# A change to a kernel

A Trainium2 kernel in Tile for eight cores. Each change is traced through the code before it is run; then its result is given, and at the end why.

## The inputs

From the reference program:

~~~python
D_MODEL = 1024
BATCH = 1
SEQ = 1024
DEPTH = 1
D_MIX = D_MODEL
GDN_HEADS = 4
GDN_HEAD_DIM = 128
GDN_WIDTH = GDN_HEADS * GDN_HEAD_DIM
POOL_WINDOWS = (2, 4, 8, 16)
POOL_GROUPS = len(POOL_WINDOWS)
POOL_WIDTH = D_MIX - GDN_WIDTH
POOL_GROUP_DIM = POOL_WIDTH // POOL_GROUPS
CONV_K = 4
CHUNK = 64
D_FF = ((8 * D_MODEL // 3 + 255) // 256) * 256
D_IN = 4 * GDN_WIDTH + 2 * GDN_HEADS + POOL_WIDTH
N_MOD = 9
EPS = 1e-6
kernel_name = "hybrid_gdn_pool_macaron_adaln"
_drawn_inputs = setup_float32
def setup_float32(seed: int = 0) -> dict:
    key = jax.random.key(0)
    ks = jax.random.split(key, 24)
    f32 = jnp.float32
    L, D = DEPTH, D_MODEL
    def nrm(k, shape, scale):
        return jax.random.normal(k, shape, f32) * scale
    def gain(k, shape):
        return 1.0 + 0.02 * jax.random.normal(k, shape, f32)
    dt = jnp.exp(jax.random.uniform(ks[11], (L, GDN_HEADS), f32, np.log(1e-3), np.log(1e-1)))
    return {
        "x": nrm(ks[0], (BATCH, SEQ, D), 1.0),
        "c": nrm(ks[1], (BATCH, D), 1.0),
        "w_ada": nrm(ks[2], (L, D, N_MOD * D), 0.5 * D ** -0.5),
        "b_ada": nrm(ks[3], (L, N_MOD * D), 0.01),
        "norm_ffn1": gain(ks[4], (L, D)),
        "ffn1_gate": nrm(ks[5], (L, D, D_FF), D ** -0.5),
        "ffn1_up": nrm(ks[6], (L, D, D_FF), D ** -0.5),
        "ffn1_down": nrm(ks[7], (L, D_FF, D), D_FF ** -0.5),
        "norm_mix": gain(ks[8], (L, D)),
        "w_in": nrm(ks[9], (L, D, D_IN), D ** -0.5),
        "conv_w": nrm(ks[10], (L, CONV_K, 3 * GDN_WIDTH), CONV_K ** -0.5),
        "a_log": jnp.log(jax.random.uniform(ks[12], (L, GDN_HEADS), f32, 1.0, 16.0)),
        "dt_bias": dt + jnp.log(-jnp.expm1(-dt)),
        "gdn_norm": gain(ks[13], (L, GDN_HEAD_DIM)),
        "pool_w": nrm(ks[14], (L, POOL_GROUPS, POOL_GROUP_DIM, POOL_GROUP_DIM), POOL_GROUP_DIM ** -0.5),
        "pool_scale": gain(ks[15], (L, POOL_WIDTH)),
        "w_out": nrm(ks[16], (L, D_MIX, D), D_MIX ** -0.5),
        "norm_ffn2": gain(ks[17], (L, D)),
        "ffn2_gate": nrm(ks[18], (L, D, D_FF), D ** -0.5),
        "ffn2_up": nrm(ks[19], (L, D, D_FF), D ** -0.5),
        "ffn2_down": nrm(ks[20], (L, D_FF, D), D_FF ** -0.5),
        "final_norm": gain(ks[21], (D,)),
    }
def setup_float32(seed=0):
    import zlib
    import numpy as np
    out = dict(_drawn_inputs(seed))
    spreads = {}
    factors = {'b_ada': 5.518,
     'norm_ffn1': 8.0,
     'norm_mix': 8.0,
     'a_log': 2.745,
     'gdn_norm': 38.744,
     'pool_scale': 28.714,
     'norm_ffn2': 40.699,
     'final_norm': 7.84}
    for name, (base, spread) in spreads.items():
        noise = np.random.default_rng([zlib.crc32(name.encode()), seed]).standard_normal(out[name].shape)
        drawn = base * np.exp(spread * noise) if base else spread * noise
        out[name] = __import__('jax').numpy.asarray(drawn.astype(out[name].dtype))
    for name, factor in factors.items():
        out[name] = (out[name] * factor).astype(out[name].dtype)
    return out
def setup_inputs():
    return {k: jnp.asarray(v).astype(jnp.bfloat16) for k, v in setup_float32(0).items()}
~~~

## The kernel

This version passes the check below. Parts that the changes do not touch are left out, as marked.

~~~python
import math
import concourse.bass as bass
from concourse import mybir
from concourse.libnrt import PhysicalAddress, get_dma_mask_from_physical, logical_to_physical_core_id
BF = mybir.dt.bfloat16
F32 = mybir.dt.float32
I32 = mybir.dt.int32
AF = mybir.ActivationFunctionType
ALU = mybir.AluOpType
AX = mybir.AxisListType
GROUPS = [list(range(8))]
ALL = ("core_a", "core_b", "hbm")
# ... lines 13 to 18 stand in the diff
KSTEPS = [[(3 * r + c, r) for r in range(7)] + ([(21, 7)] if c == 2 else []) for c in range(3)]
def input_shard_spec():
    return {"w_ada": (None, ALL, None), "c": (None, ALL)}
def kernel(tc, ins, outs):
    nc = tc.nc
    pid = nc.partition_id()
    with (
        tc.sbuf_pool(name="const", bufs=1) as cp,
        tc.sbuf_pool(name="big", bufs=1) as bp,
        tc.sbuf_pool(name="arena_w", bufs=1) as aw,
        tc.sbuf_pool(name="arena_p", bufs=1) as ap,
        tc.sbuf_pool(name="work", bufs=2) as wp,
# ... lines 31 to 33 left out
    ):
        _body(tc, nc, pid, ins, outs, cp, bp, aw, ap, wp, op, pp, pq)
def _body(tc, nc, pid, ins, outs, cp, bp, aw, ap, wp, op, pp, pq):
    def bank(name, dtype=F32):
        return pp.tile([128, 512 if dtype == F32 else 1024], dtype, tag="bank", name=name)
    def bank2(name, dtype=F32):
        return pq.tile([128, 512 if dtype == F32 else 1024], dtype, tag="bank2", name=name)
    def H(t, h):
        return t[:, h * 128:(h + 1) * 128]
    def pv(t, n):
        return t.rearrange("p (h t) -> p h t", h=n)
    def W(name, shape, dtype, offset):
        return aw.tile(shape, dtype, name=name, offset=offset)
    def P(name, shape, dtype, offset):
        return ap.tile(shape, dtype, name=name, offset=offset)
    def exchange(out, in_, **kw):
        with tc.collective(replica_groups=GROUPS, shared_outs=[out], sems=1) as cc:
            (recv,) = cc.sems
            inc = cc.remote_dma_broadcast_einops(out, in_, remote_sem=recv, **kw)
            cc.wait_inc(recv, inc, acquire=[out])
    def dep(later, earlier, sync=True):
        tc.add_manual_dep(later.ins, earlier.ins.name, mybir.DependencyInfo(
            mybir.DependencyClass.Sync if sync else mybir.DependencyClass.NoSync, mybir.DependencyReason.DATA), reason="order")
    tab = {"load": None, "users": []}
    def table(name):
        ld = nc.scalar.preload_act_table_set(name)
        for ins_ in tab["users"]:
            dep(ld, ins_, False)
        tab["load"], tab["users"] = ld, []
    def act_t(*a, **kw):
        ins_ = nc.scalar.activation(*a, **kw)
        dep(ins_, tab["load"], False)
        tab["users"].append(ins_)
        return ins_
    loads = []
    def load(out, in_, lag=3):
        ins_ = nc.sync.dma_start(out=out, in_=in_)
        if lag and len(loads) >= lag:
            dep(ins_, loads[-lag])
        loads.append(ins_)
        return ins_
# ... lines 75 to 81 stand in the diff
    nc.sync.dma_start(out=wadaA[:, 0:2048], in_=ins["w_ada"][0, :, 0:2048])
    load(xt[:, 2], xv[:, 2])
    load(xt[:, 3], xv[:, 3], 0)
# ... lines 85 to 97 stand in the diff
    nc.sync.dma_start(out=rowb[8:16, :], in_=ins["norm_ffn2"][0].rearrange("(a p) -> a p", p=128))
    nc.sync.dma_start(out=rowb[16:20, :], in_=ins["pool_scale"][0].rearrange("(a p) -> a p", p=128))
# ... lines 100 to 106 stand in the diff
    load(u1[:, 4:8], uv1[:, 4:8, bass.ds(off, 384)])
    xo = P("xo", [128, 1024], BF, 40448)
    load(xo[:], ins["x"][0, bass.ds(pid * 128, 128), :])
    xh = P("xh", [HL, 1024], BF, 42496)
    nc.sync.dma_start(out=xh[:], in_=ins["x"][0, bass.ds(hoff, HL), :])
    alog = cp.tile([128, 4], BF, name="alog")
    nc.sync.dma_start(out=alog[:], in_=ins["a_log"][0].partition_broadcast(128))
    dtb = cp.tile([128, 4], BF, name="dtb")
    nc.sync.dma_start(out=dtb[:], in_=ins["dt_bias"][0].partition_broadcast(128))
    load(wadaA[:, 2048:3584], ins["w_ada"][0, :, 2048:3584])
    load(wadaA[:, 3584:5120], ins["w_ada"][0, :, 3584:5120])
    wd1 = bp.tile([128, 22, 1024], BF, name="wd1", tag="wd")
    wdv = ins["ffn1_down"][0].rearrange("(g p) d -> p g d", p=128)
    for g in range(0, 22, 2):
        load(wd1[:, g:g + 2], wdv[:, g:g + 2])
    pw = bp.tile([128, 4, 128], BF, name="pw")
    load(pw[:], ins["pool_w"][0].rearrange("g i o -> i g o"))
    fnb = bp.tile([128, 1024], BF, name="fnb")
# ... lines 125 to 131 left out
    ident = cp.tile([128, 128], BF, name="ident")
# ... lines 133 to 135 left out
    epst = cp.tile([128, 1], F32, name="epst")
# ... lines 137 to 151 left out
    vec = cp.tile([128, 101], F32, name="vec")
    def modpart(lo, hi, nm, wada, base):
        n = hi - lo
        ps = bank("ps_mod" + nm)
# ... lines 156 to 161 left out
        exchange(every[:], part[:], repeat="R p f -> S p R f")
        return every, cpy
    def modsum(lo, hi, every):
        i1 = nc.vector.tensor_reduce(modc[:, lo:hi], every[:].rearrange("p r f -> p f r"), axis=AX.X, op=ALU.add)
        nc.vector.tensor_tensor(modc[:, lo:hi], modc[:, lo:hi], vec[:, lo:hi], op=ALU.add)
        return i1
    sc = cp.tile([128, 3, 8], F32, name="sc")
    def scales(i, m, v):
        nc.vector.tensor_scalar(sc[:, i], modc[:, m * 8:m * 8 + 8], 1.0, None, op0=ALU.add)
        return nc.vector.tensor_tensor(sc[:, i], sc[:, i], vec[:, v:v + 8], op=ALU.mult)
    def warm(n, after=None, bk=None):
        ps = (bk or bank)("warm")
        mm = after
        for _ in range(n):
            m1 = nc.tensor.matmul(ps[:, 0:256], lhsT=ones[:], rhs=wsrc[:], start=True, stop=True)
            if mm is not None:
# ... lines 178 to 210 stand in the diff
                    dep(i1, last["a"], False)
            else:
                i1 = nc.vector.scalar_tensor_tensor(junk[:], xt[:, i], 1.0, xt[:, i], op0=ALU.mult, op1=ALU.mult,
# ... lines 214 to 226 stand in the diff
        for k in range(8):
            ps = bank2("ps_tr", BF)
            for i in range(4):
                nc.tensor.transpose(ps[:, i * 128:(i + 1) * 128], xt[:, hf * 4 + i, k * 128:(k + 1) * 128], ident[:])
            dst = hT[:, k, hf * 512:(hf + 1) * 512]
            if k in (1, 4, 7):
                last["a"] = nc.scalar.activation(dst, ps[:, 0:512], AF.Identity, scale=sc[:, 0, k:k + 1], bias=modc[:, k:k + 1])
            else:
                last["v"] = nc.vector.tensor_scalar(dst, ps[:, 0:512], sc[:, 0, k:k + 1], modc[:, k:k + 1],
                                                    op0=ALU.mult, op1=ALU.add)
    norm_half(0)
    lastv = last["v"]
    def gate_up(gt, ut, rhs, width, nm, place, recvs):
# ... lines 240 to 242 left out
        def gate(c, hf):
            pgs[c] = bank("ps_g%d" % c)
# ... lines 245 to 269 left out
        for c in range(3):
            recvs.append(place("rc%s%d" % (nm, c), [128, 8, width], BF, 16384 + (3 + c) * 16 * width))
        with tc.collective(replica_groups=GROUPS, shared_outs=[r_[:] for r_ in recvs], sems=3) as cc:
            sems = cc.sems
            incs = []
            for c in range(3):
                gate(c, 1)
                up(c, 1)
                incs.append(cc.remote_dma_broadcast_einops(recvs[c][:], acts[c][:], remote_sem=sems[c],
                                                           rearrange="R p S f -> S p R f"))
                if c == 1:
                    cc.wait_inc(sems[0], incs[0], acquire=[recvs[0][:]])
            cc.wait_inc(sems[1], incs[1], acquire=[recvs[1][:]])
            cc.wait_inc(sems[2], incs[2], acquire=[recvs[2][:]])
    rc1 = []
    ffn1 = gate_up(g1, u1, lambda k, hf: hT[:, k, hf * 512:(hf + 1) * 512], TE, "1", P, rc1)
# ... lines 286 to 291 stand in the diff
    table("silu_and_others")
    trif = W("trif", [128, 128], F32, 1600)
    nc.gpsimd.memset(trif[:], 1.0)
    nc.gpsimd.affine_select(out=trif[:], in_=trif[:], compare_op=ALU.is_ge, fill=0.0, base=0,
                            pattern=[[1, 128]], channel_multiplier=-1)
    tri = cp.tile([128, 128], BF, name="tri")
    dep(nc.vector.tensor_copy(tri[:], trif[:]), lastv, False)
# ... lines 299 to 302 left out
    maskt = cp.tile([128, 128], F32, name="maskt")
    nc.gpsimd.memset(maskt[:], 0.0)
    nc.gpsimd.affine_select(out=maskt[:], in_=maskt[:], compare_op=ALU.is_ge, fill=-1e30, base=0,
                            pattern=[[1, 128]], channel_multiplier=-1)
    ii = W("ii", [128, 128], I32, 0)
    nc.gpsimd.iota(ii[:], pattern=[[0, 128]], base=0, channel_multiplier=1)
    jj = W("jj", [128, 128], I32, 512)
# ... lines 310 to 329 left out
    for g in range(4):
# ... lines 331 to 335 left out
        nc.vector.tensor_scalar(head, head, -1.0 / w, None, op0=ALU.add)
        nc.vector.tensor_scalar(head, head, flagn[:], 1.0 / w, op0=ALU.mult, op1=ALU.add)
    win = W("win", [128, 8, 2568], BF, 0)
    winv = ins["w_in"][0].rearrange("(k p) f -> p k f", p=128)
    for lo_, hi_ in ((2048, 2304), (512, 768), (768, 1024), (1024, 1280), (1280, 1536), (0, 256), (256, 512),
                     (1536, 1792), (1792, 2048), (2304, 2568)):
        for k in (0, 4):
            load(win[:, k:k + 4, lo_:hi_], winv[:, k:k + 4, lo_:hi_])
    next(ffn1)
    xoT = op.tile([128, 8, TE], BF, name="xoT")
    hm = cp.tile([128, 2, 8], F32, name="hm")
    everyb, _ = modpart(16, 40, "b", wadaA, 0)
# ... lines 348 to 354 stand in the diff
    for q in range(2):
        ps = bank2("ps_xo", BF)
        for k in range(4):
            nc.tensor.transpose(ps[:, k * 128:(k + 1) * 128], xo[:, (4 * q + k) * 128:(4 * q + k + 1) * 128], ident[:])
        nc.vector.tensor_copy(xoT[:, 4 * q:4 * q + 4, HL:TE], ps[:, 0:512].rearrange("p (k t) -> p k t", t=128))
    ps = bank2("ps_xh", BF)
    for k in range(8):
        nc.tensor.transpose(ps[:, k * HL:(k + 1) * HL], xh[:, k * 128:(k + 1) * 128], ident[0:HL, 0:HL])
    nc.vector.tensor_copy(xoT[:, :, 0:HL], ps[:, 0:8 * HL].rearrange("p (k t) -> p k t", t=HL))
    next(ffn1, None)
    table("natural_log_exp_and_others")
    JB = [(0, 3), (3, 6), (6, 8)]
    dps = [bank("ps_d%d" % b) for b in range(3)]
    for c in range(2):
        for n, (g, r) in enumerate(KSTEPS[c]):
            for b, (j0, j1) in enumerate(JB):
                for j in range(j0, j1):
                    nc.tensor.matmul(dps[b][:, (j - j0) * TE:(j - j0 + 1) * TE],
# ... lines 373 to 384 left out
    def norm_T(xT, w, si, shift, out, nm):
        ps = bank("ps_n" + nm)
        for j0, j1 in JB:
            sq = wp.tile([128, 3 * TE], BF, name="sqn")
            nc.scalar.activation(sq[:, 0:(j1 - j0) * w], xT[:, j0:j1].rearrange("p j t -> p (j t)"), AF.Square)
            for j in range(j0, j1):
                mm = nc.tensor.matmul(ps[:, 0:w], lhsT=ones[:], rhs=sq[:, (j - j0) * w:(j - j0 + 1) * w], start=j == 0, stop=j == 7)
# ... lines 392 to 411 left out
    h2T = op.tile([128, 8, TE], BF, name="h2T")
# ... lines 413 to 442 left out
    ps = bank2("ps_ba")
# ... lines 444 to 463 left out
    def project(ch, bk, ev=None):
        ps = bk("ps_pj%d" % ch)
        for m in range(2):
            for k in range(8):
                nc.tensor.matmul(ps[:, m * PRE:(m + 1) * PRE], lhsT=win[:, k, (ch + m) * 128:(ch + m + 1) * 128],
                                 rhs=h2T[:, k, TE - PRE:TE], start=(m == 0 and k == 0), stop=(m == 1 and k == 7))
        src = ps[:, 0:2 * PRE].rearrange("p (m t) -> p m t", t=PRE)
        nc.vector.tensor_scalar(pre[:, ch:ch + 2, 0:4], src[:, :, 0:4], flag[:], None, op0=ALU.mult)
        (ev or nc.scalar.copy)(pre[:, ch:ch + 2, 4:PRE], src[:, :, 4:PRE])
    def conv(ch, bk, dst, n):
        ps = bk("ps_cv%d" % ch)
        for h in range(n):
            for t in range(4):
                nc.tensor.matmul(H(ps, h), lhsT=diag[:, t * 12 + ch + h], rhs=pre[:, ch + h, t + 1:t + 129],
                                 start=(h == 0 and t == 0), stop=(h == n - 1 and t == 3))
        th = wp.tile([128, 512], F32, name="ri")
        act_t(th[:, 0:n * 128], ps[:, 0:n * 128], AF.Tanh, scale=0.5)
        nc.vector.scalar_tensor_tensor(dst, th[:, 0:n * 128], 1.0, ps[:, 0:n * 128], op0=ALU.add, op1=ALU.mult)
    kS = P("kS", [128, 512], BF, 24672)
    qS = P("qS", [128, 512], BF, 25696)
# ... lines 484 to 488 left out
    ps = bank2("ps_gc")
# ... lines 490 to 493 left out
    tt = cp.tile([128, 12], F32, name="tt")
# ... lines 495 to 499 left out
    pgc = bank2("ps_gcb")
# ... lines 501 to 505 left out
    Lm = P("Lm", [128, 7, 512], BF, 30208)
# ... lines 507 to 511 left out
    DT, Dn, psG = [None, None], [None, None], [None, None]
    idb = ident[:].unsqueeze(1).to_broadcast([128, 2, 128])
    for p in range(2):
        sq = wp.tile([128, 256], BF, name="sqk")
        nc.scalar.activation(sq[:], kS[:, p * 256:(p + 1) * 256], AF.Square)
        psG[p] = bank("ps_G")
        for m in range(2):
            nc.tensor.matmul(H(psG[p], m), lhsT=H(kS, 2 * p + m), rhs=H(kS, 2 * p + m), start=m == 0, stop=False)
        for m in range(2):
            nc.tensor.matmul(psG[p][:, 256 + m:257 + m], lhsT=H(sq, m), rhs=ones[:, 0:1], start=False, stop=m == 1)
        dn = wp.tile([128, 256], F32, name="dn")
        for m in range(2):
            h = 2 * p + m
            nc.vector.scalar_tensor_tensor(H(dn, m), H(pgc, h), tt[:, h:h + 1], maskn[:], op0=ALU.subtract, op1=ALU.add)
        act_t(decn[:, p * 256:(p + 1) * 256], dn[:], AF.Exp, scale=-1.0)
    for p in range(2):
        h2 = slice(2 * p, 2 * p + 2)
        nc.vector.tensor_scalar(ssk[:, h2], psG[p][:, 256:258], 4.0 * EPS, None, op0=ALU.add)
        nc.vector.reciprocal(rk2[:, h2], ssk[:, h2])
        nc.vector.tensor_tensor(brk2[:, h2], rk2[:, h2], beta[:, h2], op=ALU.mult)
# ... lines 532 to 538 stand in the diff
        for m in range(2):
            nc.tensor.transpose(H(ps, m), H(Lm[:, 0], 2 * p + m), ident[:])
        Dn[p] = wp.tile([128, 256], BF, name="Dn%d" % p)
# ... lines 542 to 573 stand in the diff
        src = wadaB1[:, j * 128:(j + 1) * 128] if j < 16 else wadaB2[:, (j - 16) * 128:(j - 15) * 128]
        nc.tensor.matmul(ps[:, j:j + 1], lhsT=src, rhs=cs[:], start=True, stop=True)
    partc = cp.tile([128, n], F32, name="partc")
    nc.vector.tensor_copy(partc[:], ps[:, 0:n])
    everyc = cp.tile([128, 8, n], F32, name="everyc")
    exchange(everyc[:], partc[:], repeat="R p f -> S p R f")
    modsum(40, 72, everyc)
    scales(2, 7, 88)
    pT = P("pT", [128, 4, TE], F32, 27744)
    for q in range(2):
        ps = bank2("ps_p")
        for m in range(2):
            for k in range(8):
                col = 2056 + (2 * q + m) * 128
                nc.tensor.matmul(ps[:, m * TE:(m + 1) * TE], lhsT=win[:, k, col:col + 128],
                                 rhs=h2T[:, k, :], start=(m == 0 and k == 0), stop=(m == 1 and k == 7))
        nc.scalar.copy(pT[:, 2 * q:2 * q + 2, :], ps[:, 0:2 * TE].rearrange("p (m t) -> p m t", t=TE))
# ... lines 591 to 595 left out
    lo = 0
    pooled = wp.tile([128, 512], F32, name="ri")[:].rearrange("p (g t) -> p g t", t=128)
# ... lines 598 to 607 left out
    ps = bank2("ps_kn", BF)
    for h in range(4):
        nc.tensor.transpose(H(ps, h), H(kS, h), ident[:])
    for h in range(4):
        nc.vector.tensor_scalar(kd[:, h], H(ps, h), et[:, 8 + h:9 + h], None, op0=ALU.mult)
        nc.scalar.activation(ruw[:, h, 128:256], H(ps, h), AF.Identity, scale=bege[:, h:h + 1])
    rka = cp.tile([128, 4], F32, name="rka")
    rkb = cp.tile([128, 4], F32, name="rkb")
    nc.vector.tensor_scalar(rka[:].bitcast(I32), ssk[:].bitcast(I32), -0.5, float(0x5F3759DF), op0=ALU.mult, op1=ALU.add)
    for _ in range(3):
        nc.vector.tensor_tensor(rkb[:], rka[:], rka[:], op=ALU.mult)
        nc.vector.scalar_tensor_tensor(rkb[:], rkb[:], -0.5, ssk[:], op0=ALU.mult, op1=ALU.mult)
        nc.vector.scalar_tensor_tensor(rka[:], rkb[:], 1.5, rka[:], op0=ALU.add, op1=ALU.mult)
    nc.vector.scalar_tensor_tensor(rka[:], rka[:], 0.5, beta[:], op0=ALU.mult, op1=ALU.mult)
    for p in range(2):
        project(8 + 2 * p, bank2)
    conv(8, bank2, vS[:], 4)
    ps = bank2("ps_vn", BF)
    for h in range(4):
        nc.tensor.transpose(H(ps, h), H(vS, h), ident[:])
    for h in range(4):
        nc.scalar.activation(ruw[:, h, 0:128], H(ps, h), AF.Identity, scale=rka[:, h:h + 1])
# ... lines 630 to 667 stand in the diff
    cc = cm.__enter__()
    sem1, sem2 = cc.sems
    u = op.tile([128, 4, 128], BF, name="u")
    wn = op.tile([128, 4, 128], BF, name="wn")
    send1 = op.tile([128, 8, 192], BF, name="send1")
    s1v = send1[:].rearrange("p (h t) c -> p h t c", t=2)
    for p in range(2):
        h2 = slice(2 * p, 2 * p + 2)
        ps = bank("ps_uw")
        for m in range(2):
            nc.tensor.matmul(ps[:, m * 256:(m + 1) * 256], lhsT=H(DT[p], m), rhs=ruw[:, 2 * p + m], start=m == 0, stop=m == 1)
        pw_ = ps[:].rearrange("p (m c) -> p m c", c=256)
        nc.vector.tensor_scalar(wn[:, h2], pw_[:, :, 128:256], -1.0, None, op0=ALU.mult)
        nc.scalar.copy(u[:, h2], pw_[:, :, 0:128])
        ps = bank("ps_AB")
        for m in range(2):
            nc.tensor.matmul(H(ps, m), lhsT=ident[:], rhs=cdi[:, 2 * p + m], start=m == 0, stop=False)
        for m in range(2):
            nc.tensor.matmul(H(ps, m), lhsT=wn[:, 2 * p + m], rhs=kd[:, 2 * p + m], start=False, stop=False)
        for m in range(2):
            lastab = nc.tensor.matmul(H(ps, 2 + m), lhsT=kd[:, 2 * p + m], rhs=u[:, 2 * p + m], start=False, stop=m == 1)
        nc.scalar.copy(s1v[:, h2, 0, 0:128], pv(ps[:, 0:256], 2))
        nc.vector.tensor_copy(s1v[:, h2, 1, 0:128], pv(ps[:, 0:256], 2))
# ... lines 691 to 696 stand in the diff
        dep(mm, lastab, False)
# ... lines 698 to 712 stand in the diff
                w_half(m, b)
# ... lines 714 to 739 stand in the diff
    nc.vector.memset(epsq[:], 512.0 * EPS * EPS)
    og = wp.tile([128, 512], F32, name="ri")
    for p in range(2):
        pp_ = slice(p * 256, (p + 1) * 256)
        pso = bank("ps_o")
        for m in range(2):
            dep(nc.tensor.matmul(H(pso, m), lhsT=u[:, 2 * p + m], rhs=H(inT, 2 * p + m), start=m == 0, stop=False), prev, False)
        for m in range(2):
            h = 2 * p + m
            nc.tensor.matmul(H(pso, m), lhsT=recv2[:, 2 * h:2 * h + 2].rearrange("p a b -> p (a b)"), rhs=H(qp, h),
                             start=False, stop=m == 1)
        sq = wp.tile([128, 256], BF, name="sqk")
        nc.scalar.activation(sq[:], pso[:, 0:256], AF.Square)
        ps = bank("ps_on")
        nc.tensor.matmul(ps[:, 0:256], lhsT=ones[:], rhs=sqq[:, pp_], start=True, stop=False)
        laston = nc.tensor.matmul(ps[:, 0:256], lhsT=ones[:], rhs=sq[:], start=False, stop=True)
        ro = wp.tile([128, 256], F32, name="dn")
        act_t(ro[:], ps[:, 0:256], AF.Ln, scale=1.0 / 128, bias=epsq[:])
# ... lines 758 to 764 stand in the diff
    warm(12, laston)
    w_out((0, 1))
    x2T = P("x2T", [128, 8, 128], F32, 16384)
    for b in range(2):
        for j in range(4):
            for m in (2, 3):
                nc.tensor.matmul(H(wps[b], j), lhsT=wo[:, m, (4 * b + j) * 128:(4 * b + j + 1) * 128], rhs=mix[:, m],
                                 start=False, stop=(j == 3 and m == 3))
        for j in range(4):
            d = 4 * b + j
            if d in (1, 4, 6):
                t_ = P("x2s%d" % d, [128, 128], F32, 23552 + 512 * d)
                nc.scalar.activation(t_[:], H(wps[b], j), AF.Identity, scale=modc[:, 40 + d:41 + d])
                nc.gpsimd.tensor_tensor(x2T[:, d], t_[:], x1T[:, d, HL:TE], op=ALU.add)
            else:
                nc.vector.scalar_tensor_tensor(x2T[:, d], H(wps[b], j), modc[:, 40 + d:41 + d], x1T[:, d, HL:TE],
                                               op0=ALU.mult, op1=ALU.add)
# ... lines 782 to 784 left out
    for q in range(2):
        ps = bank("ps_x2")
        for k in range(4):
            mm = nc.tensor.transpose(H(ps, k), x2T[:, 4 * q + k], identf[:])
            dep(mm, last["nm"], False)
        dep(nc.scalar.copy(x2n[:, q * 512:(q + 1) * 512], ps[:]), last["na"], False)
    hinc = [cc.remote_dma_broadcast_einops(hall[q][:], h3[:, 4 * q:4 * q + 4].rearrange("p k t -> p (k t)"),
                                           remote_sem=cc.sems[q], repeat="R p f -> S p R f") for q in range(2)]
    for q in range(2):
        cc.wait_inc(cc.sems[q], hinc[q], acquire=[hall[q][:]])
# ... lines 795 to 799 left out
    for nm, wt, bk in (("g", gl, bank), ("u", ul, bank2)):
        for b, n in ((0, 4), (1, 2)):
            ps = lps[nm, b] = bk("ps_l" + nm)
            for m in range(n):
                for k in range(8):
                    i_ = 4 * b + m
                    mm = nc.tensor.matmul(H(ps, m), lhsT=wt[:, k, i_ * 128:(i_ + 1) * 128], rhs=h3[:, k],
                                          start=(m == 0 and k == 0), stop=(m == n - 1 and k == 7))
                    nmm += 1
                    if nmm == 48:
                        gatemm = mm
    for b, n in ((0, 4), (1, 2)):
        sg = wp.tile([128, 512], BF, name="sg")
        act_t(sg[:, 0:n * 128], lps["g", b][:, 0:n * 128], AF.Silu)
# ... lines 814 to 816 left out
    m8d = P("m8d", [128, 8, 128], BF, 26624)
    for k in range(8):
        dep(nc.vector.tensor_scalar(m8d[:, k], ident[:], hm[:, 1, k:k + 1], None, op0=ALU.mult), last["nv"], False)
    m8b = P("m8b", [128, 1024], F32, 28672)
    for q in range(2):
        ps = bank("ps_m8")
        nc.tensor.matmul(ps[:], lhsT=ones[:], rhs=m8d[:, 4 * q:4 * q + 4].rearrange("p k t -> p (k t)"),
                         start=True, stop=True)
        nc.vector.tensor_copy(m8b[:, q * 512:(q + 1) * 512], ps[:])
    wdb = W("wdb", [128, 12, 1024], BF, 16384)
    for n, g in enumerate([8, 10, 12, 14, 1, 3, 5, 7, 9, 11, 13, 15]):
        wrow[g] = wdb[:, n]
        ld = load(wdb[:, n], wdv2[:, g])
# ... lines 830 to 841 stand in the diff
    for c in range(2):
        for hf in range(2):
            pg, pu = bank("ps_g"), bank2("ps_u")
            for ps, wt in ((pg, g2), (pu, u2)):
                for k in range(8):
                    nc.tensor.matmul(ps[:], lhsT=wt[:, k, c * 128:(c + 1) * 128], rhs=hv[k // 4][:, 4 * hf:4 * hf + 4, k % 4, :],
                                     start=k == 0, stop=k == 7)
            sg = wp.tile([128, 512], BF, name="sg")
            act_t(sg[:], pg[:], AF.Silu)
            nc.vector.tensor_tensor(act2[c][:, 4 * hf:4 * hf + 4].rearrange("p s t -> p (s t)"), sg[:], pu[:], op=ALU.mult)
        incs.append(cc.remote_dma_broadcast_einops(rc2[c][:], act2[c][:], remote_sem=sems[c], rearrange="R p S f -> S p R f"))
    for c in range(2):
        cc.wait_inc(sems[c], incs[c], acquire=[rc2[c][:]])
    table("natural_log_exp_and_others")
    def route(arm, src, dst):
        base = arm.logical - arm.logical % 8
        a, b = (logical_to_physical_core_id(base + r, arm.node_id_4) for r in (src, dst))
        return PhysicalAddress.from_phys(b, node_id=arm.node_id_4), get_dma_mask_from_physical(a, b)
    def to_rank0(dst, src, sem):
        for arm in tc.SwitchCoreId([mybir.EngineType.Pool]):
            me = arm.logical % 8
            if me:
                to, mask = route(arm, me, 0)
                cc.remote_dma(dst(me), src, remote_sem=sem, pid=to.pnc, routing_id=to.rid, dma_engine_mask=mask)
# ... lines 866 to 872 stand in the diff
    for q, a in ((0, 0), (1, 0), (0, 1), (1, 1), (2, 0), (2, 1), (3, 0), (3, 1)):
        qs = slice(COLS[q], COLS[q + 1])
        wq = COLS[q + 1] - COLS[q]
        yq = yps[q][:, 0:wq]
        st = (st0, st1)[a]
        for n, (lt, g) in enumerate(st):
            mm = nc.tensor.matmul(yq, lhsT=lt, rhs=wrow[g][:, qs], start=(a == 0 and n == 0), stop=(a == 1 and n == 7))
            if n == 0 and prev is not None:
                dep(mm, prev, False)
        prev = mm
        if a == 0:
            continue
        nc.vector.tensor_tensor(x3[:, qs], yq, m8b[:, qs], op=ALU.mult)
        nc.vector.tensor_tensor(x3[:, qs], x3[:, qs], x2n[:, qs], op=ALU.add)
# ... lines 887 to 908 stand in the diff
~~~

## The check

Each version is built for the chip and then run in the instruction-level simulator with its race detector on. The run must end, and the outputs must be finite and agree with the reference within bounds. A version can fail by a data race, a semaphore race, a deadlock, NaN or inf, wrong values, a read of memory that it has not written, or a refusal by the build. The simulator fills memory that was never written with NaN and refuses most reads of bytes that still belong to an earlier tile. Tile gives a tile its slot at its first write; tiles of one tag take their slots in the order in which the code first writes them, while other ready work may be reordered; a deadlock over slots is found when the kernel is built.

## Change 1, to the kernel above

~~~diff
--- before.py
+++ after.py
@@ -13,6 +13,8 @@
 EPS = 1e-6
 HL = 16
 TE = 128 + HL
+OW = 1026
+SENDS = ((0, 640), (640, 896), (896, OW))
 COLS = [0, 320, 640, 896, 1024]
 DIAGS = [t * 12 + b + h for b in (4, 8, 0) for h in range(4) for t in range(4)]
 PRE = 132
@@ -75,7 +77,7 @@
     table("natural_log_exp_and_others")
     c_sb = cp.tile([128, 1], BF, name="c_sb")
     nc.sync.dma_start(out=c_sb[:], in_=ins["c"][:].rearrange("o p -> p o"))
-    xt = bp.tile([128, 8, 1024], BF, name="xt", tag="xt")
+    xt = bp.tile([128, 8 * OW], BF, name="xt", tag="xt")[:, 0:8192].rearrange("p (i d) -> p i d", d=1024)
     xv = ins["x"][0].rearrange("(i p) d -> p i d", p=128)
     load(xt[:, 0:2], xv[:, 0:2])
     wadaA = P("wadaA", [128, 5120], BF, 30208)
@@ -85,13 +87,6 @@
     rowa = cp.tile([128, 128], BF, name="rowa")
     nc.sync.dma_start(out=rowa[0:72, :], in_=ins["b_ada"][0].rearrange("(a p) -> a p", p=128))
     nc.sync.dma_start(out=rowa[72:80, :], in_=ins["norm_ffn1"][0].rearrange("(a p) -> a p", p=128))
-    off = nc.s_assert_within(pid * 384 - ((pid + 1) // 8) * 256, 0, 2432, skip_runtime_bounds_check_because="pid is in 0..7")
-    hoff = nc.s_assert_within(pid * 128 - HL + ((8 - pid) // 8) * HL, 0, 1008, skip_runtime_bounds_check_because="pid is in 0..7")
-    gv1 = ins["ffn1_gate"][0].rearrange("(k p) f -> p k f", p=128)
-    uv1 = ins["ffn1_up"][0].rearrange("(k p) f -> p k f", p=128)
-    g1 = bp.tile([128, 8, 384], BF, name="g1", tag="gw")
-    u1 = bp.tile([128, 8, 384], BF, name="u1", tag="uw")
-    load(g1[:, 0:4], gv1[:, 0:4, bass.ds(off, 384)], 0)
     rowb = cp.tile([32, 128], BF, name="rowb")
     nc.vector.memset(rowb[:], 0.0)
     nc.sync.dma_start(out=rowb[0:8, :], in_=ins["norm_mix"][0].rearrange("(a p) -> a p", p=128))
@@ -100,7 +95,13 @@
     nc.sync.dma_start(out=rowb[20:21, :], in_=ins["gdn_norm"][:])
     crow = cp.tile([48, 128], BF, name="crow")
     nc.sync.dma_start(out=crow[:], in_=ins["conv_w"][0].rearrange("t (c p) -> (t c) p", p=128))
-    early = [load(g1[:, 4:8], gv1[:, 4:8, bass.ds(off, 384)], 0)]
+    off = nc.s_assert_within(pid * 384 - ((pid + 1) // 8) * 256, 0, 2432, skip_runtime_bounds_check_because="pid is in 0..7")
+    hoff = nc.s_assert_within(pid * 128 - HL + ((8 - pid) // 8) * HL, 0, 1008, skip_runtime_bounds_check_because="pid is in 0..7")
+    gv1 = ins["ffn1_gate"][0].rearrange("(k p) f -> p k f", p=128)
+    uv1 = ins["ffn1_up"][0].rearrange("(k p) f -> p k f", p=128)
+    g1 = bp.tile([128, 8, 384], BF, name="g1", tag="gw")
+    u1 = bp.tile([128, 8, 384], BF, name="u1", tag="uw")
+    early = [load(g1[:, q:q + 4], gv1[:, q:q + 4, bass.ds(off, 384)], 0) for q in (0, 4)]
     load(xt[:, 4:6], xv[:, 4:6])
     load(xt[:, 6:8], xv[:, 6:8])
     load(u1[:, 0:4], uv1[:, 0:4, bass.ds(off, 384)])
@@ -178,33 +179,26 @@
                 dep(m1, mm, False)
             mm = m1
         return mm
-    warm(26)
+    warm(22)
     everya, cpya = modpart(0, 16, "a", wadaA, 0)
-    dep(early[0], cpya)
+    for ld in early:
+        dep(ld, cpya)
     pst = bank("ps_rows", BF)
     nc.tensor.transpose(pst[:, 0:80], rowa[0:80, :], ident[0:80, 0:80])
     nc.vector.tensor_copy(vec[:, 0:80], pst[:, 0:80])
-    pst = bank("ps_rowb", BF)
-    nc.tensor.transpose(pst[:, 0:21], rowb[0:21, :], ident[0:21, 0:21])
-    nc.vector.tensor_copy(vec[:, 80:101], pst[:, 0:21])
-    pst = bank("ps_crow", BF)
-    nc.tensor.transpose(pst[:, 0:48], crow[:], ident[0:48, 0:48])
-    cw = cp.tile([128, 48], F32, name="cw")
-    nc.vector.tensor_copy(cw[:], pst[:, 0:48])
     ss = cp.tile([128, 8], F32, name="ss")
-    sh3 = cp.tile([128, 2], F32, name="sh3")
+    sh3 = cp.tile([128, 2, 2], F32, name="sh3")
     rs = cp.tile([128, 8], F32, name="rs")
     hT = P("hT", [128, 8, 1024], BF, 0)
     last = {}
     def norm_half(hf):
-        s4 = slice(hf * 4, hf * 4 + 4)
         for i in range(hf * 4, hf * 4 + 4):
             junk = W("junk%d" % i, [128, 1024], BF, 4096 + 2048 * (i % 4))
-            if i == 3:
-                nc.scalar.activation(junk[:, 0:512], xt[:, i, 0:512], AF.Square, accum_out=sh3[:, 0:1])
+            if hf == 0 and i >= 2:
+                nc.scalar.activation(junk[:, 0:512], xt[:, i, 0:512], AF.Square, accum_out=sh3[:, i - 2, 0:1])
                 nc.vector.scalar_tensor_tensor(junk[:, 512:1024], xt[:, i, 512:1024], 1.0, xt[:, i, 512:1024],
-                                               op0=ALU.mult, op1=ALU.mult, accum_out=sh3[:, 1:2])
-                nc.vector.tensor_tensor(ss[:, 3:4], sh3[:, 0:1], sh3[:, 1:2], op=ALU.add)
+                                               op0=ALU.mult, op1=ALU.mult, accum_out=sh3[:, i - 2, 1:2])
+                nc.vector.tensor_tensor(ss[:, i:i + 1], sh3[:, i - 2, 0:1], sh3[:, i - 2, 1:2], op=ALU.add)
             elif i % 2 == 0:
                 i1 = nc.scalar.activation(junk[:], xt[:, i], AF.Square, accum_out=ss[:, i:i + 1])
                 if hf == 1:
@@ -214,13 +208,13 @@
                                                     accum_out=ss[:, i:i + 1])
                 if hf == 1:
                     dep(i1, last["v"], False)
-        act_t(rs[:, s4], ss[:, s4], AF.Ln, scale=1.0 / 1024, bias=epst[:])
-        act_t(rs[:, s4], rs[:, s4], AF.Exp, scale=-0.5)
-        for i in range(hf * 4, hf * 4 + 4):
-            if hf == 0 and i % 2:
-                nc.scalar.activation(xt[:, i], xt[:, i], AF.Copy, scale=rs[:, i:i + 1])
-            else:
-                nc.vector.tensor_scalar(xt[:, i], xt[:, i], rs[:, i:i + 1], None, op0=ALU.mult)
+            grp = {0: {1: (0, 2), 2: (2, 3), 3: (3, 4)}, 1: {7: (4, 8)}}[hf].get(i)
+            if grp:
+                gs = slice(*grp)
+                act_t(rs[:, gs], ss[:, gs], AF.Ln, scale=1.0 / 1024, bias=epst[:])
+                act_t(rs[:, gs], rs[:, gs], AF.Exp, scale=-0.5)
+                for n in range(*grp):
+                    nc.vector.tensor_scalar(xt[:, n], xt[:, n], rs[:, n:n + 1], None, op0=ALU.mult)
         if hf == 0:
             modsum(0, 16, everya)
             scales(0, 1, 72)
@@ -286,6 +280,13 @@
     next(ffn1)
     norm_half(1)
     lastv = last["v"]
+    pst = bank("ps_rowb", BF)
+    nc.tensor.transpose(pst[:, 0:21], rowb[0:21, :], ident[0:21, 0:21])
+    nc.vector.tensor_copy(vec[:, 80:101], pst[:, 0:21])
+    pst = bank("ps_crow", BF)
+    nc.tensor.transpose(pst[:, 0:48], crow[:], ident[0:48, 0:48])
+    cw = cp.tile([128, 48], F32, name="cw")
+    nc.vector.tensor_copy(cw[:], pst[:, 0:48])
     nega = cp.tile([128, 4], F32, name="nega")
     dep(act_t(nega[:], alog[:], AF.Exp), last["a"], False)
     nc.vector.tensor_scalar(nega[:], nega[:], -1.0, None, op0=ALU.mult)
@@ -348,7 +349,7 @@
     modsum(16, 40, everyb)
     scales(1, 4, 80)
     nc.vector.tensor_scalar(hm[:, 0], modc[:, 16:24], 0.5, None, op0=ALU.mult)
-    dw = bp.tile([128, 8192], BF, name="dw", tag="xt")
+    dw = bp.tile([128, 8 * OW], BF, name="dw", tag="xt")
     diag = dw[:, 0:6144].rearrange("p (t c) -> p t c", c=128)
     for n, t in enumerate(DIAGS):
         (nc.vector if n % 4 == 0 else nc.gpsimd).tensor_scalar(diag[:, t], ident[:], cw[:, t:t + 1], 0.0, op0=ALU.mult, op1=ALU.add)
@@ -532,7 +533,7 @@
         for m in range(2):
             h = 2 * p + m
             nc.vector.scalar_tensor_tensor(H(M, h), H(psG[p], m), brk2[:, h:h + 1], H(decn, h), op0=ALU.mult, op1=ALU.mult)
-        for b in range(3):
+        for b in range(1):
             nc.vector.tensor_tensor(pv(Lm[:, b, p * 256:(p + 1) * 256], 2), pv(M[:, p * 256:(p + 1) * 256], 2),
                                     lmask[:, b].unsqueeze(1).to_broadcast([128, 2, 128]), op=ALU.mult)
         ps = bank("ps_L0", BF)
@@ -542,32 +543,40 @@
         nc.vector.tensor_tensor(pv(Dn[p][:], 2), idb, pv(Lm[:, 0, p * 256:(p + 1) * 256], 2), op=ALU.subtract)
         DT[p] = wp.tile([128, 256], BF, name="DT%d" % p)
         nc.vector.tensor_tensor(pv(DT[p][:], 2), idb, pv(ps[:, 0:256], 2), op=ALU.subtract)
-    for b in range(3, 7):
+    for b in range(1, 7):
         for p in range(2):
             lastl = nc.gpsimd.tensor_tensor(pv(Lm[:, b, p * 256:(p + 1) * 256], 2), pv(M[:, p * 256:(p + 1) * 256], 2),
                                     lmask[:, b].unsqueeze(1).to_broadcast([128, 2, 128]), op=ALU.mult)
+    chain = [None]
+    def seq(mm):
+        if chain[0] is not None:
+            dep(mm, chain[0], False)
+        chain[0] = mm
     for b in range(1, 7):
+        psy = []
         for p in range(2):
             ps = bank("ps_Y")
             for m in range(2):
-                nc.tensor.matmul(H(ps, m), lhsT=H(Lm[:, b], 2 * p + m), rhs=H(DT[p], m), start=m == 0, stop=m == 1)
+                seq(nc.tensor.matmul(H(ps, m), lhsT=H(Lm[:, b], 2 * p + m), rhs=H(DT[p], m), start=m == 0, stop=m == 1))
+            psy.append(ps)
+        for p in range(2):
             pd = bank("ps_D")
             if b < 6:
                 for m in range(2):
                     nc.tensor.matmul(H(pd, 2 + m), lhsT=ident[:], rhs=H(Dn[p], m), start=m == 0, stop=False)
             Y = wp.tile([128, 256], BF, name="Y%d" % p)
-            nc.scalar.activation(Y[:], ps[:, 0:256], AF.Copy, scale=-1.0)
+            nc.scalar.activation(Y[:], psy[p][:, 0:256], AF.Copy, scale=-1.0)
             for m in range(2):
-                nc.tensor.matmul(H(pd, m), lhsT=H(Dn[p], m), rhs=H(Y, m), start=(b == 6 and m == 0), stop=(b == 6 and m == 1))
+                seq(nc.tensor.matmul(H(pd, m), lhsT=H(Dn[p], m), rhs=H(Y, m), start=(b == 6 and m == 0), stop=(b == 6 and m == 1)))
             if b < 6:
                 for m in range(2):
-                    nc.tensor.matmul(H(pd, 2 + m), lhsT=H(Y, m), rhs=H(Dn[p], m), start=False, stop=m == 1)
+                    seq(nc.tensor.matmul(H(pd, 2 + m), lhsT=H(Y, m), rhs=H(Dn[p], m), start=False, stop=m == 1))
             old = DT[p]
             DT[p] = wp.tile([128, 256], BF, name="DT%d" % p)
             nc.vector.tensor_tensor(DT[p][:], pd[:, 0:256], old[:], op=ALU.add)
             if b < 6:
                 Dn[p] = wp.tile([128, 256], BF, name="Dn%d" % p)
-                nc.scalar.copy(Dn[p][:], pd[:, 256:512])
+                (nc.scalar.copy if p == 0 else nc.vector.tensor_copy)(Dn[p][:], pd[:, 256:512])
     n = 32
     ps = bank2("ps_modc")
     for j in range(n):
@@ -630,38 +639,6 @@
     cdi = P("cdi", [128, 4, 128], BF, 23648)
     for h in range(4):
         nc.gpsimd.tensor_scalar(cdi[:, h], ident[:], et[:, 4 + h:5 + h], 0.0, op0=ALU.mult, op1=ALU.add)
-    for p in range(2):
-        project(2 * p, bank2)
-    conv(0, bank2, qS[:], 4)
-    zg = P("zg", [128, 512], BF, 19552)
-    ps = bank2("ps_z")
-    for m in range(4):
-        for k in range(8):
-            nc.tensor.matmul(H(ps, m), lhsT=win[:, k, 1536 + m * 128:1536 + (m + 1) * 128],
-                             rhs=h2T[:, k, HL:TE], start=(m == 0 and k == 0), stop=(m == 3 and k == 7))
-    th = wp.tile([128, 512], F32, name="ri")
-    act_t(th[:], ps[:], AF.Tanh, scale=0.5)
-    nc.vector.scalar_tensor_tensor(zg[:], th[:], 1.0, ps[:], op0=ALU.add, op1=ALU.mult)
-    gcol = cp.tile([128, 1], F32, name="gcol")
-    nc.vector.tensor_scalar(gcol[:], vec[:, 100:101], 0.5, None, op0=ALU.mult)
-    dect = P("dect", [128, 512], BF, 22624)
-    for p in range(2):
-        dn = wp.tile([128, 256], F32, name="dn")
-        for m in range(2):
-            h = 2 * p + m
-            nc.vector.scalar_tensor_tensor(H(dn, m), H(pgc, h), tt[:, h:h + 1], maskt[:], op0=ALU.subtract, op1=ALU.add)
-        act_t(dect[:, p * 256:(p + 1) * 256], dn[:], AF.Exp)
-    egcb = P("egcb", [128, 512], BF, 20576)
-    act_t(egcb[:], pgc[:], AF.Exp)
-    qdT = W("qdT", [128, 512], BF, 2048)
-    nc.vector.tensor_tensor(qdT[:], qS[:], egcb[:], op=ALU.mult)
-    ps = bank2("ps_KQ")
-    for h in range(4):
-        nc.tensor.matmul(H(ps, h), lhsT=H(kS, h), rhs=H(qS, h), start=h == 0, stop=h == 3)
-    inT = W("inT", [128, 512], BF, 4096)
-    nc.vector.tensor_tensor(inT[:], ps[:], dect[:], op=ALU.mult)
-    sqq = W("sqq", [128, 512], BF, 5120)
-    nc.scalar.activation(sqq[:], qS[:], AF.Square, scale=0.128)
     recv1 = P("recv1", [128, 8, 192], BF, 41472)
     recv2 = P("recv2", [128, 8, 64], BF, 44544)
     cm = tc.collective(replica_groups=GROUPS, shared_outs=[recv1[:], recv2[:]], sems=2)
@@ -691,6 +668,20 @@
         (nc.scalar.copy if p == 0 else nc.vector.tensor_copy)(
             send1[:, 4 * p:4 * p + 4, 128:192], ps[:, 256:512].rearrange("p (s v) -> p s v", v=64))
     inc1 = cc.remote_dma_broadcast_einops(recv1[:], send1[:], remote_sem=sem1, rearrange="R p S f -> S p R f")
+    for p in range(2):
+        project(2 * p, bank2)
+    conv(0, bank2, qS[:], 4)
+    dect = P("dect", [128, 512], BF, 22624)
+    for p in range(2):
+        dn = wp.tile([128, 256], F32, name="dn")
+        for m in range(2):
+            h = 2 * p + m
+            nc.vector.scalar_tensor_tensor(H(dn, m), H(pgc, h), tt[:, h:h + 1], maskt[:], op0=ALU.subtract, op1=ALU.add)
+        act_t(dect[:, p * 256:(p + 1) * 256], dn[:], AF.Exp)
+    egcb = P("egcb", [128, 512], BF, 20576)
+    act_t(egcb[:], pgc[:], AF.Exp)
+    qdT = P("qdT", [128, 512], BF, 21600)
+    nc.vector.tensor_tensor(qdT[:], qS[:], egcb[:], op=ALU.mult)
     ps = bank2("ps_pw")
     for g in range(4):
         mm = nc.tensor.matmul(H(ps, g), lhsT=pw[:, g], rhs=pld[:, g], start=g == 0, stop=g == 3)
@@ -698,15 +689,16 @@
     mix = op.tile([128, 8, 128], BF, name="mix")
     for g in range(4):
         nc.scalar.activation(mix[:, 4 + g], H(ps, g), AF.Identity, scale=vec[:, 96 + g:97 + g])
-    psq = bank2("ps_Q")
+    ps = bank2("ps_KQ")
     for h in range(4):
-        nc.tensor.matmul(H(psq, h), lhsT=ident[:], rhs=H(qdT, h), start=h == 0, stop=False)
-    for h in range(4):
-        nc.tensor.matmul(H(psq, h), lhsT=wn[:, h], rhs=H(inT, h), start=False, stop=h == 3)
-    qp = W("qp", [128, 512], BF, 6144)
-    nc.scalar.copy(qp[:], psq[:])
-    table("natural_log_exp_and_others")
-    wps = [bank2("ps_w0"), bank2("ps_w1")]
+        nc.tensor.matmul(H(ps, h), lhsT=H(kS, h), rhs=H(qS, h), start=h == 0, stop=h == 3)
+    inT = P("inT", [128, 512], BF, 37376)
+    nc.vector.tensor_tensor(inT[:], ps[:], dect[:], op=ALU.mult)
+    sqq = P("sqq", [128, 512], BF, 27744)
+    nc.scalar.activation(sqq[:], qS[:], AF.Square, scale=0.128)
+    gcol = cp.tile([128, 1], F32, name="gcol")
+    nc.vector.tensor_scalar(gcol[:], vec[:, 100:101], 0.5, None, op0=ALU.mult)
+    wps = []
     def w_out(ms):
         for m in ms:
             for b in range(2):
@@ -714,26 +706,60 @@
     def w_half(m, b, after=None):
         for j in range(4):
             mm = nc.tensor.matmul(H(wps[b], j), lhsT=wo[:, m, (4 * b + j) * 128:(4 * b + j + 1) * 128], rhs=mix[:, m],
-                                  start=(j == 0 and m == 4), stop=False)
+                                  start=(j == 0 and m == (5, 4)[b]), stop=False)
             if after is not None:
                 dep(mm, after, False)
                 after = mm
         return mm
-    pool_part = [(m, b) for m in (4, 5, 6, 7) for b in range(2)]
-    for m, b in pool_part[:2]:
-        prev = w_half(m, b)
-    S = W("S", [128, 8, 64], BF, 10240)
+    zg = P("zg", [128, 512], BF, 19552)
+    pz = bank2("ps_z")
+    psq = bank2("ps_Q")
+    qp = P("qp", [128, 512], BF, 28768)
+    def z_part(m, after):
+        for k in range(8):
+            mm = nc.tensor.matmul(H(pz, m), lhsT=win[:, k, 1536 + m * 128:1536 + (m + 1) * 128],
+                                  rhs=h2T[:, k, HL:TE], start=(m == 0 and k == 0), stop=(m == 3 and k == 7))
+            dep(mm, after, False)
+            after = mm
+        if m == 3:
+            th = wp.tile([128, 512], F32, name="ri")
+            act_t(th[:], pz[:], AF.Tanh, scale=0.5)
+            nc.vector.scalar_tensor_tensor(zg[:], th[:], 1.0, pz[:], op0=ALU.add, op1=ALU.mult)
+        return after
+    def q_part(after):
+        for h in range(4):
+            mm = nc.tensor.matmul(H(psq, h), lhsT=ident[:], rhs=H(qdT, h), start=h == 0, stop=False)
+            dep(mm, after, False)
+            after = mm
+        for h in range(4):
+            mm = nc.tensor.matmul(H(psq, h), lhsT=wn[:, h], rhs=H(inT, h), start=False, stop=h == 3)
+            dep(mm, after, False)
+            after = mm
+        nc.scalar.copy(qp[:], psq[:])
+        table("natural_log_exp_and_others")
+        return after
+    prev = None
+    S = P("S", [128, 8, 64], BF, 30208)
     nc.vector.memset(S[:, 0], 0.0)
     cc.wait_inc(sem1, inc1, acquire=[recv1[:]])
     nc.gpsimd.tensor_copy(S[:, 1], recv1[:, 0, 128:192])
     for c in range(1, 7):
         ps = bank("ps_S")
-        dep(nc.tensor.matmul(ps[:, 0:64], lhsT=ident[:], rhs=recv1[:, c, 128:192], start=True, stop=False), prev, False)
+        mm = nc.tensor.matmul(ps[:, 0:64], lhsT=ident[:], rhs=recv1[:, c, 128:192], start=True, stop=False)
+        if prev is not None:
+            dep(mm, prev, False)
         lasts = nc.tensor.matmul(ps[:, 0:64], lhsT=recv1[:, c, 0:128], rhs=recv1[:, 0, 128:192] if c == 1 else S[:, c], start=False, stop=True)
         nc.vector.tensor_copy(S[:, c + 1], ps[:, 0:64])
-        prev = w_half(*pool_part[1 + c], lasts)
+        if c <= 4:
+            prev = z_part(c - 1, lasts)
+        elif c == 5:
+            prev = q_part(lasts)
+        else:
+            wps.extend([bank2("ps_w0"), bank2("ps_w1")])
+            prev = w_half(4, 0, w_half(5, 0, lasts))
     inc2 = cc.remote_dma_broadcast_einops(recv2[:], S[:], remote_sem=sem2, rearrange="R p S f -> S p R f")
-    prev = warm(8, prev)
+    for m, b in ((6, 0), (7, 0), (4, 1), (5, 1), (6, 1), (7, 1)):
+        prev = w_half(m, b, prev)
     cc.wait_inc(sem2, inc2, acquire=[recv2[:]])
     cm.__exit__(None, None, None)
     epsq = cp.tile([128, 1], F32, name="epsq")
@@ -758,7 +784,7 @@
         act_t(ro[:], ro[:], AF.Exp, scale=-0.5)
         nc.vector.scalar_tensor_tensor(og[:, pp_], pso[:, 0:256], gcol[:], zg[:, pp_], op0=ALU.mult, op1=ALU.mult)
         nc.vector.tensor_tensor(mix[:, 2 * p:2 * p + 2].rearrange("p h t -> p (h t)"), og[:, pp_], ro[:], op=ALU.mult)
-    oall = bp.tile([128, 8, 1024], BF, name="oall", tag="xt")
+    oall = bp.tile([128, 8 * OW], BF, name="oall", tag="xt")[:].rearrange("p (r d) -> p r d", d=OW)
     hall = [W("hall%d" % q, [128, 8, 512], BF, 8192 * q) for q in range(2)]
     cm = tc.collective(replica_groups=GROUPS, shared_outs=[hall[0][:], hall[1][:]], sems=2)
     cc = cm.__enter__()
@@ -830,12 +856,10 @@
         if n < 3:
             dep(ld, gatemm)
     hv = [h_[:].rearrange("p r (k t) -> p r k t", t=128) for h_ in hall]
-    dep(nc.gpsimd.memset(oall[:].rearrange("p r d -> p (r d)").bitcast(F32), 0.0), gatemm)
-    rfall = cp.tile([128, 8], F32, name="rfall")
-    nc.gpsimd.memset(rfall[:], 0.0)
+    dep(nc.gpsimd.memset(oall.rearrange("p r d -> p (r d)").bitcast(F32), 0.0), gatemm)
     act2 = [P("act2%d" % c, [128, 8, 128], BF, 32768 + 2048 * c) for c in range(2)]
     rc2 = [P("rc2%d" % c, [128, 8, 128], BF, 36864 + 2048 * c) for c in range(2)]
-    cm = tc.collective(replica_groups=GROUPS, shared_outs=[rc2[0][:], rc2[1][:], oall[:], rfall[:]], sems=3)
+    cm = tc.collective(replica_groups=GROUPS, shared_outs=[rc2[0][:], rc2[1][:], oall], sems=3)
     cc = cm.__enter__()
     sems = cc.sems
     incs = []
@@ -866,7 +890,7 @@
     yps = [bank("ps_y%d" % q) for q in range(4)]
     s2 = cp.tile([128, 4], F32, name="s2")
     x3 = P("x3", [128, 1024], F32, 8192)
-    x3g = P("x3g", [128, 1024], BF, 12288)
+    x3g = P("x3g", [128, OW], BF, 12288)
     st0 = [(actl[:, i_], 16 + i_) for i_ in range(6)] + [(rc2[0][:, r], 2 * r) for r in range(8)]
     st1 = [(rc2[1][:, r], 2 * r + 1) for r in range(8)]
     prev = None
@@ -887,22 +911,21 @@
         junk = bank2("junk2")
         nc.scalar.activation(junk[:, 0:wq], x3[:, qs], AF.Square, accum_out=s2[:, q:q + 1])
         nc.vector.tensor_tensor(x3g[:, qs], x3[:, qs], fnb[:, qs], op=ALU.mult)
-    rf = cp.tile([128, 1], F32, name="rf")
-    nc.vector.tensor_reduce(rf[:], s2[:], axis=AX.X, op=ALU.add)
-    act_t(rf[:], rf[:], AF.Ln, scale=1.0 / 1024, bias=epst[:])
-    act_t(rf[:], rf[:], AF.Exp, scale=-0.5)
-    for q in range(4):
-        to_rank0(lambda me: oall[:, me, COLS[q]:COLS[q + 1]], x3g[:, COLS[q]:COLS[q + 1]], sems[2])
-    to_rank0(lambda me: rfall[:, me:me + 1], rf[:], sems[2])
+    rf = x3g[:, 1024:OW].bitcast(F32)
+    nc.vector.tensor_reduce(rf, s2[:], axis=AX.X, op=ALU.add)
+    act_t(rf, rf, AF.Ln, scale=1.0 / 1024, bias=epst[:])
+    act_t(rf, rf, AF.Exp, scale=-0.5)
+    for lo, hi in SENDS:
+        to_rank0(lambda me: oall[:, me, lo:hi], x3g[:, lo:hi], sems[2])
     for arm in tc.SwitchCoreId([mybir.EngineType.Pool]):
         if arm.logical % 8 == 0:
-            total = 5 * sum(bin(route(arm, r, 0)[1]).count("1") for r in range(1, 8))
-            cc.wait_inc(sems[2], total, acquire=[oall[:], rfall[:]])
+            total = len(SENDS) * sum(bin(route(arm, r, 0)[1]).count("1") for r in range(1, 8))
+            cc.wait_inc(sems[2], total, acquire=[oall])
     cm.__exit__(None, None, None)
     ov = outs[0][0].rearrange("(r p) d -> p r d", p=128)
     fo = P("fo", [128, 8, 1024], BF, 16384)
-    nc.vector.tensor_scalar(fo[:, 0], x3g[:], rf[:], None, op0=ALU.mult)
+    nc.vector.tensor_scalar(fo[:, 0], x3g[:, 0:1024], rf, None, op0=ALU.mult)
     nc.sync.dma_start(out=ov[:, 0], in_=fo[:, 0])
     for r in range(1, 8):
-        nc.vector.tensor_scalar(fo[:, r], oall[:, r], rfall[:, r:r + 1], None, op0=ALU.mult)
+        nc.vector.tensor_scalar(fo[:, r], oall[:, r, 0:1024], oall[:, r, 1024:OW].bitcast(F32), None, op0=ALU.mult)
         nc.sync.dma_start(out=ov[:, r], in_=fo[:, r])
~~~

### Trace

1. Hunks in order, as alterations only.
 - `OW = 1026` and `SENDS`.
 - Tag `xt`: `xt`, `dw` and `oall` become 8208 bf16.
 - The `g1` loads and `off`/`hoff` move down; both loads are in `early`.
 - `warm(22)`. `norm_half` splits tiles 2 and 3 into `sh3` [128,2,2], with Ln/Exp per group.
 - `ps_rowb`, `ps_crow`, `vec[:, 80:101]` and `cw` move after `norm_half(1)`.
 - `Lm` blocks 1 and 2 move to Pool. The inverse loop gets two `ps_Y` banks, a `seq` chain, and a DVE copy for `Dn[1]`.
 - The q and decay work moves after the first broadcast. z and Q become fillers in the scan.
 - `qdT`, `inT`, `sqq`, `qp` and `S` move from arena W to P.
 - `w_half` gets new starts and order; `warm(8)` goes.
 - `rfall` goes. `rf` lives in `x3g[:, 1024:1026]`, with three sends instead of five.

2. Do the moved loads close a cycle? Both `g1` loads wait for `cpya`, which needs `wadaA[:, 0:2048]` and `c_sb`. Both of those are issued earlier on the sync queue. With lag 3, `xt[:, 4:6]` waits for `loads[-3]`, which is the `xt[:, 3]` load. `xt[:, 6:8]` waits for the first `g1` half, and `u1[:, 0:4]` for the second. Nothing that `cpya` needs waits for those. `hoff` is still defined before `xh`. No cycle.

3. `norm_half(0)`: i=0 goes to ScalarE and i=1 to VectorE, then group (0,2) takes Ln, Exp and scaling of tiles 0 and 1. At i=2, `sh3[:, 0, 0:1]` and `sh3[:, 0, 1:2]` add into `ss[:, 2:3]`, then group (2,3). i=3 uses `sh3[:, 1]`, then (3,4). For hf=1 only i=7 has a group, (4,8), after all four sums. Each `ss` column is written before its Ln, and each tile is scaled once.

4. Is `vec[:, 80:101]` or `cw` read before its new writer? `norm_half(0)` calls `scales(0, 1, 72)`, columns 72 to 79, and `modsum(0, 16)`; both lie in the earlier `vec[:, 0:80]`. `scales(1, 4, 80)` and the `diag` loop over `cw` come later, as do columns 88, 96 and 100. For the banks, `gate_up` may hold `pgs[0..2]`, three at most. `yps` needs four `bank` slots, so at least one remains, and `ps_rowb` and `ps_crow` each free it by a copy. The body of `gate_up` is partly left out.

5. Inverse loop. First writes on tag `bank` are Y0, Y1, D0, D1, then the next Y0. At b=1, Y0 is freed by the scaled copy into `Y`, so the next Y0 has a slot while D0 and D1 are live. The chain runs Y0, Y1, D0, D1, then b=2; each link needs only earlier results. In `pd`, `H(pd, 2)` starts with the identity and clears the bank's bits; `H(pd, 0)` then overwrites on clear bits, as the Trainium skill's PSUM page describes. The identity product needs only `Dn[p]`, which `H(pd, 0)` also needs, plus the later `Y`. At b=6 the start is on `H(pd, 0)`. The DVE copy of `Dn[1]` reads PSUM into bf16 SBUF, which is legal. The Pool masks touch `M`, `lmask` and `Lm`, none of them matmul outputs.

6. Does deferred z find `win` overwritten? The old `qdT` (W 2048), `inT`, `sqq`, `qp` and `S` lay inside `win`, bytes 0 to 41088 of W. All five left W. The next printed W writer is `hall`, after the scan. The old code from the z block to the first use of `wo` is printed and loads no `wo`; its placement is left out, and it likely does not rest on `win` bytes.

7. P ranges: `zg` 19552–20576, `egcb` to 21600, `qdT` to 22624, `dect` to 23648, `cdi` to 24672, `kS` to 25696, `qS` to 26720. `sqq` 27744–28768 and `qp` to 29792 lie on `pT` (27744–30048), which feeds the pooling traced earlier. `S` 30208–31232 lies on `Lm`, dead after the inverse. `inT` 37376 starts where `Lm` ends (30208 + 7168). An old owner there matters only if it is read after `inT`'s first write. `ruw`, `kd` and `pld` have had their last reads by then. Some P offsets are left out, so this rests on printed reads.

8. `recv1` (41472–44544) and `recv2` are now acquired before `project(0)` and `conv(0)`. Could `pre` lie under them? Its placement is left out, and no printed line puts it there. `kS` and `qS` do not.

9. Scan with fillers: c=1..4 runs `z_part(0..3)`, with `pz` started once at m=0, k=0. c=5 runs `q_part`; c=6 creates `wps`. Arguments evaluate inside first, so `w_half(5, 0)` runs before `w_half(4, 0)`, matching start `m == 5` for b=0. The list then runs 6 and 7 on b=0, and 4, 5, 6, 7 on b=1 with start at 4. All eight halves occur once. `prev is None` is guarded at c=1.

10. Slots of `bank2`: `pgc` has its last read in `egcb`. After that come `ps_pw`, `ps_KQ`, `pz`, `psq`, then the two long-lived `wps`. `pz` is drained at c=4 and `psq` by the copy to `qp`; neither drain needs `wps`. Tag `ri` keeps its order: conv, z, `og`.

11. Activation tables: Tanh of `conv(0)`, Exp of `dect` and `egcb`, and Tanh of z are all registered before `table("natural_log_exp_and_others")` in `q_part`. The load is ordered behind them, and the next registered user is the Ln of the output norm.

12. Tail. `oall` row r holds its scale at byte 2052r + 2048, a multiple of 4, so the F32 view is aligned. The memset covers 4104 F32 words, the whole tile. `x3g` spans 12288–14340, four bytes past the old end. A live neighbour at 14336 would matter, but none is printed; `x2n`'s and `actl`'s offsets are left out. Sends 0–640, 640–896 and 896–1026 cover all columns once, and the last one reads `rf` after its Exp. Three sends per core match `len(SENDS)` in `total`, and `sems[2]` is waited on at the full count. Unreached rows on other cores read zeros.

13. Weighing. The riskiest new accesses are the late reads of `win` in `z_part` and the four-byte growth of `x3g`. The first is closed by moving all five tiles to P; the second meets no live printed tile. Starts, semaphore counts and bank orders hold. The remaining doubt is in unprinted arena offsets, where a clash could show as a slot deadlock. The forecast is a pass.

Verdict before the run: it passes the check (chance of passing: 77 in 100).

### Result

The version produced NaN or inf.

~~~text
concourse.bass_interp.WorkerFailure: Worker process crashed during simulation: 4 (exit code 1), 8 (exit code 1)
Worker 4 raised bass_rust.NonfiniteError: x3g_2231 has 1 nan elements, 0.006009615384615385%
(The other workers' errors are in this exception's `raised`, and on stderr.)
~~~

## Trying a fix

The message counts 1 NaN as 0.006009615384615385% of what was read from `x3g`, so 16640 elements were read: 128 partitions by 130 columns. Among the sends only `x3g[:, 896:1026]` has that width. Columns 0 to 1023 hold bf16 products, but `rf` stores an fp32 in columns 1024 and 1025. Its low half is arbitrary mantissa bits, and read as bf16 they can have an all-ones exponent with a nonzero mantissa. One partition did; `rf` itself need not be NaN. Folding `rf` into the bf16 row set this off. The send has to name its bits as fp32. A word made of two products takes its exponent from the upper, finite bf16, so the whole slice can use that view. The receiver already reads products and scale each in its own dtype; no other printed read mixes them.

~~~diff
--- before.py
+++ after.py
@@ -917,5 +917,5 @@
     act_t(rf, rf, AF.Exp, scale=-0.5)
     for lo, hi in SENDS:
-        to_rank0(lambda me: oall[:, me, lo:hi], x3g[:, lo:hi], sems[2])
+        to_rank0(lambda me: oall[:, me, lo:hi].bitcast(F32), x3g[:, lo:hi].bitcast(F32), sems[2])
     for arm in tc.SwitchCoreId([mybir.EngineType.Pool]):
         if arm.logical % 8 == 0:
~~~

Both sides of each send become fp32, so nothing is cast and the bytes stay the same. The bounds 0, 640, 896 and 1026 are even and a row of `oall` is 2052 bytes, so every view is aligned. Three sends and `total` are unchanged. Products are still read as bf16 on rank 0, so a real NaN there still shows. The remaining risk is a fault behind this one, in the wait on `oall` or in left-out arena offsets. Chance of passing: 88 in 100.

The patched version passed the check.

The run confirms that naming the send's bits as F32 clears the finiteness check; the patched version was not run on a chip. The patch only quiets the check, because the same bytes move in the same three sends and no order is added. It gives up the bf16 check of those columns at the sends; rank 0 still reads the products as bf16. The code shows no second place to mend.

## Why change 1 failed

The deciding rule, which the message and the repair show together, is that what a `remote_dma` reads must be finite in the dtype in which it is viewed. Before the change `rf[:]` went from its own F32 tile into the F32 tile `rfall`, so no bf16 view covered the scale.

On a chip a plain DMA copies bytes, as the Trainium skill's DMA page describes, so only the checker objects.

The trace in hindsight. Step 12 went wrong. It noted that "the last one reads `rf` after its Exp" and checked alignment, column cover, ordering and counts, but not the dtype in which the send views those columns. It assumed that a byte-correct transfer is acceptable.

The printed lines showed otherwise: `x3g` is declared BF, `rf` is an F32 view of its last two columns, and `to_rank0` got `x3g[:, lo:hi]` without a bitcast. The check lists "NaN or inf" as a failure of its own, apart from "wrong values". If the low halves are taken as uniformly random, 254 of 65536 patterns are a bf16 NaN, about 1 in 258. With 128 rows on each of seven senders, roughly 3.5 hits are expected, so the failure was foreseeable.

Step 10 began its list after the last read of `pgc`, so it did not cover the `bank2` tiles of `project(0)`, `project(2)` and `conv(0)`, which the code writes while `pgc` is still to be read. The gap played no part in this failure. Step 13 ranked offsets as the remaining doubt and never named this send. What step 12 says of alignment, column cover and the number of sends holds, and the patched version keeps all three.

To carry over. When a change packs an fp32 value into columns of a bf16 tile, check the dtype in which every later read, sends included, views those columns: the low half can be a bf16 NaN to a finiteness check though the bytes are right.
